# A change to a kernel

A Trainium2 kernel in raw Bass. Each change is traced through the code before it is run; then its result is given, and at the end why.

## The inputs

From the reference program:

~~~python
D_MODEL = 1024
BATCH = 1
SEQ = 256
DEPTH = 2
N_A_LAYERS = (DEPTH + 1) // 2
N_C_LAYERS = DEPTH // 2
D_FF = 4 * D_MODEL
EPS = 1e-6
NEG = -1e30
CONV_WIDTH = D_MODEL // 2
CONV_GROUPS = 8
CONV_K = 3
MLA_HEADS = 8
MLA_NOPE = 64
MLA_ROPE = 32
MLA_V = 64
MLA_KV_RANK = 256
MLA_Q_RANK = 3 * MLA_KV_RANK
ROPE_THETA = 10000.0
MLA_Q_BLOCK = 128
A_IN = 3 * CONV_WIDTH + MLA_Q_RANK + MLA_KV_RANK + MLA_ROPE
A_MIX = CONV_WIDTH + MLA_HEADS * MLA_V
NSA_HEADS = 16
NSA_GROUPS = 4
NSA_REP = NSA_HEADS // NSA_GROUPS
NSA_DH = 64
CMP_LEN = 32
CMP_STRIDE = 16
SLC_LEN = 64
N_SEL = 16
WINDOW = 512
NSA_Q_BLOCK = 32
FORCE_BONUS = 1e4
KV_W = NSA_GROUPS * NSA_DH
C_MIX = NSA_HEADS * NSA_DH
C_IN = C_MIX + 6 * KV_W + 3 * NSA_HEADS
CHUNK = 64
N_META = 16
PAD_FRONT = 128 - N_META
Q_BLOCK = 128
NORM_EPS = 1e-6
NEG_INF = -1e30
A_HEADS = 8
A_DIM = 64
IDX_HEADS = 8
IDX_DIM = 64
IDX_SCALE = (IDX_DIM ** -0.5) * (IDX_HEADS ** -0.5)
TOPK_MAX = 256
B_HEADS = 4
B_DK = 64
B_DV = 128
def setup_inputs(seed=0):
    out = dict(first_inputs(seed))
    for name, value in second_inputs(seed + 1).items():
        if name != "x":
            out[name + "_2"] = value
    return out
def setup_inputs(seed=0):
    import zlib
    import numpy as np
    out = dict(_drawn_inputs(seed))
    spreads = {}
    factors = {'a_q_norm': 6.515,
     'a_kv_norm': 4.178,
     'c_cmp_pe_k': 8.0,
     'rel_bias_2': 8.0,
     'norm_g_2': 3.895,
     'final_g_2': 2.878,
     'gla_gate_b_2': 5.421}
    for name, (base, spread) in spreads.items():
        noise = np.random.default_rng([zlib.crc32(name.encode()), seed]).standard_normal(out[name].shape)
        drawn = base * np.exp(spread * noise) if base else spread * noise
        out[name] = __import__('jax').numpy.asarray(drawn.astype(out[name].dtype))
    for name, factor in factors.items():
        out[name] = (out[name] * factor).astype(out[name].dtype)
    return out
~~~

## The kernel

This version passes the check below. Parts that the changes do not touch are left out, as marked.

~~~python
from collections import namedtuple
from contextlib import ExitStack
import numpy as np
import concourse.bass as bass
from concourse import mybir
F32 = mybir.dt.float32
F32R = mybir.dt.float32r
ALU = mybir.AluOpType
ACT = mybir.ActivationFunctionType
AX = mybir.AxisListType
P = 128
SEQ, D = 256, 1024
KD = D // P
# ... lines 14 to 21 left out
MLA_H, MLA_NOPE, MLA_ROPE, MLA_QD = 8, 64, 32, 96
CONV_W = 512
Q_RANK, KV_RANK = 768, 256
NSA_H, NSA_G, NSA_R, DH = 16, 4, 4, 64
CMP_LEN, CMP_STRIDE = 32, 16
N_CMP = (SEQ - CMP_LEN) // CMP_STRIDE + 1
# ... lines 28 to 32 left out
GLA_H, DK, DV = 4, 64, 128
# ... lines 34 to 44 left out
X1 = slice(META, TT)
# ... lines 46 to 77 left out
def weight_plan():
    plan = Plan()
    def feature_major(group, name, lead, col_sets, rows=None, n_rows=None, together=False, per=1):
# ... lines 81 to 87 left out
        for m, cols in enumerate(col_sets):
# ... lines 89 to 102 left out
    def spans(start, n):
        return [range(start + P * i, start + P * i + P) for i in range(n)]
    def mlp(layer):
        plan.align(HALF)
        def up(j):
            feature_major(("up", layer, j), "mlp_w1", layer, spans(P * FF_STEP * j, FF_STEP), n_rows=D,
                          together=j == 0, per=2)
# ... lines 110 to 117 left out
    o3 = 3 * CONV_W
    o4 = o3 + Q_RANK
    o5 = o4 + KV_RANK
    feature_major(("a_cq",), "a_w_in", 0, spans(o3, 6), n_rows=D, together=True)
# ... lines 122 to 134 stand in the diff
    feature_major(("c_zk",), "c_w_in", 0, spans(kv, 4) + spans(kv + 512, 2) + spans(kv + 1024, 2), n_rows=D, together=True)
    token_major("c_v", "c_w_in", 0, list(range(kv + 768, kv + 1024)) + list(range(kv + 1280, kv + 1536)), D)
    feature_major(("c_gates",), "c_w_in", 0, [range(kv + 1536, kv + 1536 + 48)], n_rows=D)
    def c_queries(m):
        feature_major(("c_q", m), "c_w_in", 0, [spans(0, 8)[m]], n_rows=D, together=True)
# ... lines 140 to 197 left out
    at = 0
# ... lines 199 to 209 left out
        at, n = PARAMS[name]
# ... lines 211 to 227 left out
def constants():
# ... lines 229 to 238 left out
    cos, sin = np.ones((P, SEQ)), np.zeros((P, SEQ))
# ... lines 240 to 242 left out
    swap = np.zeros((P, P))
    src = i.copy()
    src[64:80], src[80:96] = i[80:96], i[64:80]
    swap[src, i] = 1.0
# ... lines 247 to 257 left out
def constants_2():
# ... lines 259 to 288 left out
    swap = np.zeros((P, P))
# ... lines 290 to 304 left out
    at, places = 0, {}
# ... lines 306 to 312 left out
        at, n = places[name]
        out[:a.shape[0], at:at + n] = a
    return out
class Evacuations:
    def __init__(self):
        self.bank, self.done, self.before = {}, {}, {}
        self.n = {"dve": 0, "act": 0}
    def stage(self, banks, products):
        last = {}
        for i, (group, by, *place) in enumerate(products):
            b = place[0] if place else banks[i % len(banks)]
            self.n[by] += 1
            self.bank[group], self.done[group] = b, (by + "_evac", self.n[by])
            self.before[group] = last.get(b)
            last[b] = group
        return self
def evacuation_plan():
    def of(name, n, by):
# ... lines 331 to 339 stand in the diff
            + [(("c_q", m), "dve", 6 + m % 2) for m in range(2, KD)])
    aq, ak, kd, att = of("b_aq", 4, dve), of("b_ak", 4, dve), of("g_kd", N_CH - 1, act), of("g_att", N_CH, dve)
    gates = [(name, m) for name in ("b_gb", "b_ga") for m in range(4)]
    e.stage((2, 0, 4, 5, 3, 1, 6), of("b_small", 1, dve) + of("b_iq", 4, dve) + aq[0:2] + of("g_gate", 2, dve)
            + of("b_iw", 1, dve) + of("b_dist", 2, act) + aq[2:4] + of("g_q", 2, dve) + of("g_k", 2, dve) + of("g_v", 3, act)
# ... lines 345 to 352 stand in the diff
               at("e_dk", 2, "dve", 2), at("r_att", 2, "dve", 0), at("r_out", 1, "act", 5), at("e_dk", 3, "dve", 3), at("r_att", 3, "dve", 1),
               at("r_out", 2, "act", 4), at("r_out", 3, "act", 5)]
            + [at("e_dv", i, "act", (6, 7, 3)[i]) for i in range(3)] + [at("r_mean", h, "dve", 2) for h in range(GLA_H)]
# ... lines 356 to 381 left out
class Signals:
# ... lines 383 to 385 left out
        self.plan, self.banks = plan, banks
    def product(self, *group):
        name, value = self.plan.done[group]
        return self.all[name], value
    def emptied(self, *group):
        name, value = self.banks.done[group]
        return self.all[name], value
class Tiles:
    def __init__(self, nc, ctx, n_c1, n_c2, places, places2):
        def sb(name, shape, where=ctx, dtype=F32):
            return where.enter_context(nc.sbuf_tensor(name, shape, dtype))
        self.places, self.places2 = places, places2
        self.psum = ctx.enter_context(nc.psum_tensor("psum", [P, 8 * 512], F32))
# ... lines 399 to 403 left out
        self.ones = sb("ones", [P, P])
        self.zero_one = sb("zero_one", [P, 2])
        self.xT = sb("residual", [P, KD, TT])
        self.h_high = sb("operand_high", [P, KD, TT], dtype=F32R)
        self.h_low = sb("operand_low", [P, KD, TT], dtype=F32R)
        self.sq = sb("squares", [P, KD, TT])
        self.mT = sb("branch_out", [P, KD, TT])
        self.cols = sb("norm_columns", [P, 8])
# ... lines 412 to 420 left out
        with ExitStack() as first:
            self.con = sb("constants", [P, n_c1 - P], first)
            with ExitStack() as own:
                self.a_qn = sb("a_cq", [P, 6, SEQ], own)
                self.a_kvn = sb("a_ckv", [P, 2, SEQ], own)
                self.a_kr = sb("a_kr", [P, SEQ], own)
                self.a_conv = sb("a_conv", [P, 4, SEQ + 2], own)
                self.a_yc = sb("a_y", [P, 4, SEQ], own)
                self.a_c_high = sb("a_c_high", [P, KD, SEQ], own, F32R)
                self.a_c_low = sb("a_c_low", [P, KD, SEQ], own, F32R)
                self.a_qT = sb("a_q", [P, MLA_H, SEQ], own)
# ... lines 432 to 437 stand in the diff
                with ExitStack() as blocks:
                    self.c_zT = sb("c_z", [64, 2, NSA_G, SEQ], blocks)
                self.c_y_low = sb("c_y_low", [P, KD, SEQ], own, F32R)
# ... lines 441 to 499 left out
            self.y_low = sb("y_low", [P, KD, SEQ], own, F32R)
# ... lines 501 to 514 left out
    def bank(self, b, n=1):
        return self.psum[:, 512 * b:512 * (b + n)]
    def const(self, name):
        at, n = self.places[name]
        return self.con[:, at:at + n]
    def const2(self, name):
        at, n = self.places2[name]
        return self.con2[:, at:at + n]
    def param(self, name):
        at, n = PARAMS[name]
        return self.par[:, at:at + n]
class Order:
    def __init__(self, engine, sem):
        self.engine, self.sem, self.n = engine, sem, 0
    def step(self, ins):
        ins.then_inc(self.sem, 1)
        self.n += 1
    def after(self):
        self.engine.wait_ge(self.sem, self.n)
# ... lines 534 to 536 left out
A_UNITS, C_UNITS = MLA_H, 2 * NSA_H
# ... lines 538 to 543 left out
PRE = {name: n for n, name in enumerate(PRE_BANK)}
MIX = {name: n for n, name in enumerate(("c", "ab", "cd"))}
POST_BANK = {"a": 2, "mlp0": 1, "c": 2, "mlp1": 1}
POST = {name: n for n, name in enumerate(POST_BANK)}
PARTS = ((0, 1), (2, 3), (4, 5), (6,), (7,))
# ... lines 549 to 554 stand in the diff
GATE_AT = (0, 1, 2, 3, 4, 5, 6, 7)
def place_of(banks, m):
    n = m // 2 if m < KD - 2 else m - 3
    return banks[n], slice((m % 2) * SEQ, (m % 2 + 1) * SEQ) if m < KD - 2 else slice(0, SEQ)
def sync_program(nc, t, s, weights, out_d, n_chunks):
# ... lines 560 to 568 left out
    for n in range(2):
        sp.wait_ge(s.final_scaled, 2 * n + 2)
        sp.dma_start(out_d[:, 4 * n:4 * n + 4], t.sq[:, 4 * n:4 * n + 4, X1]).then_inc(s.result_written, 16)
    sp.wait_ge(s.result_written, 32)
class WeightRounder:
    def __init__(self, nc, t, s, plan):
        self.nc, self.t, self.s, self.plan, self.n = nc, t, s, plan, 0
    def upto(self, halves):
        nc, t, s = self.nc, self.t, self.s
        arrived = (s.chunk_arrived_0, s.chunk_arrived_1, s.chunk_arrived_2)
        while self.n < min(halves, self.plan.halves):
# ... lines 580 to 584 left out
            nc.scalar.copy(t.w_high[:, n % SPLITS, :], raw).then_inc(s.weights_rounded, 1)
            self.n += 1
    def behind(self, *group):
        self.upto(self.plan.consumed[group] + SPLITS)
    def beyond(self, group, n):
        self.upto(self.plan.consumed_by(self.plan.end[group] + n) + SPLITS)
def scalar_program(nc, t, sig, x_d, params_d, const_d, const2_d):
    act, s = nc.scalar, sig.s
    bank = t.bank
    weights = WeightRounder(nc, t, s, sig.plan)
    own = Order(act, s.act_order)
    evacuated = [0]
    def emptied(ins, *group):
        evacuated[0] += 1
        assert sig.banks.done[group] == ("act_evac", evacuated[0]), group
        ins.then_inc(s.act_evac, 1)
    def bank_of(*group):
        return bank(sig.banks.bank[group])
    def wait_product(*group):
        weights.behind(*group)
        act.wait_ge(*sig.product(*group))
    def pairs(b, n=2):
        return b[:, 0:n * SEQ].rearrange("p (m n) -> p m n", m=n)
    def root(sums, width, y, tmp):
        own.step(act.activation(tmp, sums, ACT.Ln, bias=t.zero_one[:, 1:2], scale=1.0 / width))
        own.after()
        return act.activation(y, tmp, ACT.Exp, scale=-0.5)
    def pre_square(k, toks):
        act.activation(t.sq[:, k:k + 2, toks], t.xT[:, k:k + 2, toks], ACT.Square).then_inc(s.pre_squared, 1)
# ... lines 614 to 638 left out
    def out_project(norm, n):
        for m in range(KD):
            if m < KD - 1:
                weights.behind("out", n, m)
            if m in PART_OF:
                act.wait_ge(*sig.product("out", n, m))
                post_square(PARTS[PART_OF[m]], bank(OUT_BANKS[PART_OF[m]]))
        post_root(norm)
    def mlp(layer, gain, before, last):
# ... lines 648 to 650 left out
        def up(j):
            half = j % 2
            for pair in range(2):
# ... lines 654 to 658 left out
                act.activation(hidden[:, half, mine, :], relu[:, half, mine, :], ACT.Square).then_inc(s.hidden_squared, 1)
                if j >= 2 and pair == 0:
                    act.wait_ge(*sig.product("down", layer, j - 2, KD - 1))
                act.wait_ge(s.hidden_squared, n)
                act.copy(high[:, half, mine, :], hidden[:, half, mine, :]).then_inc(s.hidden_rounded, 1)
# ... lines 664 to 668 left out
        for m in range(KD):
            if m < KD - 2:
                weights.behind("down", layer, FF_STEPS - 1, m)
            if m in PART_OF:
                act.wait_ge(*sig.product("down", layer, FF_STEPS - 1, m))
                post_square(PARTS[PART_OF[m]], bank(DOWN_BANKS[PART_OF[m]]))
        post_root(norm)
    def causal_units(first, units, bufs, head_out, between=None, turned_too=None):
        raw, prob, turned, stat = bufs
        for i in range(units + 4):
            if between is not None:
                between(i)
            if i < units:
                act.wait_ge(s.unit_topped, first + i + 1)
                if i >= PROBS:
                    act.wait_ge(s.unit_turned, first + i - PROBS + 1)
# ... lines 685 to 689 left out
            if 0 <= u < units:
                act.wait_ge(s.unit_turned, first + u + 1)
                if u >= TURNED:
                    act.wait_ge(s.unit_weighed, first + u - TURNED + 1)
                if turned_too is not None:
                    turned_too(u)
                act.copy(turned[:, u % TURNED, :], bank(2 + u % 2)[:, 0:3 * P]).then_inc(s.unit_copied, 1)
            if i >= 4:
                head_out(i - 4)
    def mixer_a():
        def ready(k):
            act.wait_ge(s.x_loaded_0 if k < 4 else s.x_loaded_1, 16)
        def room(k):
            weights.upto(k + 2 if k < 4 else sig.plan.consumed_by(6 * (k - 3)) + SPLITS)
# ... lines 704 to 745 stand in the diff
        weights.behind("c_zk")
        wait_product("c_v")
        wait_columns("c")
# ... lines 749 to 761 left out
        def between(i):
# ... lines 763 to 771 left out
        def turned_too(u):
            g, tile = u // 8, u % 8 - CMP_UNIT
            if tile in (0, 1):
                act.copy(t.c_pct[:, g, tile, :], bank(2 + u % 2)[:, CMP_COLS:CMP_COLS + P]).then_inc(s.c_cmp_copied, 1)
        def head_out(u):
            if u % 4 == 3:
                act.wait_ge(s.unit_weighed, C_FIRST + u + 1)
                act.copy(t.c_y_high[:, u // 4, :], bank(4 + u // 4 % 2)[:, 0:SEQ]).then_inc(s.y_rounded, 1)
# ... lines 780 to 792 left out
    def head_square(h, toks):
        act.activation(t.sq[:, GLA_H + h, toks], t.sq[:, h, toks], ACT.Square).then_inc(s.norm_squared, 1)
    def head_root(kind, first, h, toks, tmp):
        act.wait_ge(s.norm_summed, first + h + 1)
        sums = bank_of(kind + "_norm", h)[:, 0:toks.stop - toks.start]
        root(sums, DV, t.sq[:, GLA_H + h, toks], t.mT[:, tmp + h, toks]).then_inc(s.norm_root, 1)
    def mixer_ab():
# ... lines 800 to 846 left out
        def head_out(h):
# ... lines 848 to 892 left out
        for i in range(DSA_H + 5):
            if i in GATE_AT:
                n = GATE_AT.index(i)
                name, src, m = gates[n]
# ... lines 897 to 919 left out
        gain = t.param("norm_g")[:, 8:16]
# ... lines 921 to 1013 left out
        gain = t.param("final_g")
# ... lines 1015 to 1051 left out
    def behind(self, *group):
        self.upto(self.plan.consumed[group] + SPLITS)
    def beyond(self, group, n):
        self.upto(self.plan.consumed_by(self.plan.end[group] + n) + SPLITS)
def vector_program(nc, t, sig):
    dve, s = nc.vector, sig.s
    bank = t.bank
    weights = WeightSplitter(nc, t, s, sig.plan)
    own = Order(dve, s.dve_order)
    evacuated = [0]
    def emptied(ins, *group):
        evacuated[0] += 1
        assert sig.banks.done[group] == ("dve_evac", evacuated[0]), group
        ins.then_inc(s.dve_evac, 1)
    def bank_of(*group):
        return bank(sig.banks.bank[group])
    def wait_product(*group):
        weights.behind(*group)
        dve.wait_ge(*sig.product(*group))
    def pairs(b, n=2):
        return b[:, 0:n * SEQ].rearrange("p (m n) -> p m n", m=n)
    def newton(sums, width, y, tmp):
        own.step(dve.scalar_tensor_tensor(tmp, sums, width * EPS, y, ALU.add, ALU.mult))
        own.after()
        own.step(dve.scalar_tensor_tensor(tmp, tmp, -0.5 / width, y, ALU.mult, ALU.mult))
        own.after()
        return dve.scalar_tensor_tensor(y, tmp, 1.5, y, ALU.add, ALU.mult)
# ... lines 1079 to 1085 left out
    def first_lows(norm, gain, toks, add, room=None):
# ... lines 1087 to 1117 left out
    def add_x(k):
        rstd = t.sq[:, KD - 2, X1]
# ... lines 1120 to 1123 left out
    def scaled(dst, src, rows, n):
        rstd = t.mT[rows, 0, X1]
        return dve.tensor_tensor(dst, src, rstd if n is None else rstd[:, None, :].to_broadcast([rows.stop - rows.start, n, SEQ]), ALU.mult)
    def out_project(norm, n, gain):
        for m in range(KD):
            if m < KD - 1:
                weights.behind("out", n, m)
            if m in PART_OF:
                post_part(norm, PART_OF[m], bank(OUT_BANKS[PART_OF[m]]), gain)
        post_newton(norm)
    def mlp(layer, gain_pre, gain, before, last):
        hidden, relu, high, low = t.mlp[layer]
# ... lines 1136 to 1140 left out
        rstd = t.mT[:, 0, X1][:, None, :].to_broadcast([P, 2, SEQ])
# ... lines 1142 to 1163 left out
    def causal_units(first, units, bufs, bias, slope, gate, low, between=None):
        raw, prob, turned, stat = bufs
        def row_weights(u):
            dve.wait_ge(s.unit_exped, first + u + 1)
            own.step(dve.reciprocal(stat[:, u % PROBS, 4:6], stat[:, u % PROBS, 2:4]))
        def biased(u):
            scores = bank(u % 2)[:, 0:3 * P]
            dve.wait_ge(s.unit_scored, first + u + 1)
            if u >= RAWS:
                dve.wait_ge(s.unit_exped, first + u - RAWS + 1)
# ... lines 1174 to 1178 left out
        def tops(u):
            dve.wait_ge(s.unit_biased, first + u + 1)
# ... lines 1181 to 1206 left out
    def y_low(n, k, toks, src):
        dve.wait_ge(s.y_rounded, n)
        dve.tensor_tensor(t.h_low[:, k, toks], src, t.h_high[:, k, toks].bitcast(F32), ALU.subtract).then_inc(s.y_low, 1)
    def mixer_a():
        gain = t.param("norm_mix_pre")[:, 0:8]
        def room(k):
            weights.upto(k + 2 if k < 4 else sig.plan.consumed_by(6 * (k - 3)) + SPLITS)
        first_lows("a", gain, X1, lambda k: None, room)
# ... lines 1215 to 1260 stand in the diff
                    continue
                ins = dve.scalar_tensor_tensor(t.a_yc[:, m, :], src, w, t.a_yc[:, m, :], ALU.mult, ALU.add)
                if k == 1:
                    own.step(ins)
# ... lines 1265 to 1310 stand in the diff
        first_lows("c", gain, X1, add_x)
        last = ("down", 0, FF_STEPS - 1, KD - 1)
        weights.beyond(last, 8 * (KD - 4))
        pre_newton("c", X1)
        dve.wait_ge(*sig.product("c_zk"))
        for g in range(2):
            view, dst = pairs(bank_of("c_z", g)), t.c_zT[:, g].rearrange("p (m h) t -> p m h t", h=2)
# ... lines 1318 to 1321 left out
        for j, emb in enumerate(("pe_k", "pe_v")):
            for half in range(2):
                src = t.c_zT[:, j, :, 16 * half:16 * half + 16 * N_CMP].rearrange("p g (n l) -> p g n l", l=16)
                place = t.param(emb)[0:64, None, None, 16 * half:16 * half + 16].to_broadcast([64, NSA_G, N_CMP, 16])
                dve.tensor_tensor(t.c_blk[64 * half:64 * half + 64, j], src, place, ALU.add).then_inc(s.c_blocks, 1)
        dve.wait_ge(s.c_zeroed, 5)
        for g in range(2):
            view = pairs(bank_of("c_k", g))
# ... lines 1330 to 1338 left out
        dve.wait_ge(*sig.product("c_gates", 0))
        emptied(dve.tensor_tensor(t.mT[0:48, 2, X1], bank_of("c_gates", 0)[0:48, 0:SEQ], t.mT[0:48, 0, X1], ALU.mult), "c_gates", 0)
        weights.behind("c_gates", 0)
        def queries(m):
            dve.wait_ge(*sig.product("c_q", m))
            emptied(dve.scalar_tensor_tensor(t.c_qT[:, m, :], bank_of("c_q", m)[:, 0:SEQ], DH ** -0.5,
                                             t.mT[:, 0, X1], ALU.mult, ALU.mult), "c_q", m)
            weights.behind("c_q", m)
        queries(0)
        for j, which in enumerate("kv"):
            dve.wait_ge(*sig.product("c_hid", which))
# ... lines 1350 to 1368 left out
        dve.tensor_copy(t.c_hv4[:, :, :, 0:N_CMP],
                        t.c_gel[:, 1, :].rearrange("p (g n) -> p g n", g=NSA_G)[:, :, None, :]
                        .to_broadcast([64, NSA_G, NSA_R, N_CMP])).then_inc(s.c_hid_out, 1)
        queries(1)
        def compressed():
            dve.wait_ge(s.c_projected, 2)
            src = bank_of("c_kc", 0)[0:64, 0:60].rearrange("p (g n) -> p g n", g=NSA_G)
# ... lines 1376 to 1406 left out
        def between(i):
# ... lines 1408 to 1418 left out
        def low(u):
            if u % 4 == 3:
                dve.wait_ge(s.y_rounded, 8 + u // 4 + 1)
                dve.tensor_tensor(t.c_y_low[:, u // 4, :], bank(4 + u // 4 % 2)[:, 0:SEQ], t.c_y_high[:, u // 4, :].bitcast(F32),
                                  ALU.subtract).then_inc(s.y_low, 1)
# ... lines 1424 to 1426 left out
    def head_scale(kind, first, h, toks, tmp):
        rstd, w = t.sq[:, GLA_H + h, toks], toks.stop - toks.start
# ... lines 1429 to 1437 left out
    def mixer_ab():
        dve.wait_ge(s.constants_2_loaded, 16)
        gain, rstd = t.param("norm_g")[:, 0:8], t.mT[:, 0, T2]
# ... lines 1441 to 1452 left out
        def queries(m):
            dve.wait_ge(*sig.product("b_aq", m))
            emptied(dve.tensor_tensor(t.b_aq[:, m, :], bank_of("b_aq", m)[:, 0:TT], rstd, ALU.mult), "b_aq", m)
        def keys(m):
            dve.wait_ge(*sig.product("b_ak", m))
            dve.tensor_tensor(t.b_akz[0:64, 2 * m, :], bank_of("b_ak", m)[0:64, 0:TT], rstd[0:64], ALU.mult)
            emptied(dve.tensor_tensor(t.b_akz[64:128, 2 * m + 1, :], bank_of("b_ak", m)[64:128, 0:TT], rstd[64:128], ALU.mult), "b_ak", m)
# ... lines 1460 to 1669 left out
        gain, rstd = t.param("norm_g")[:, 8:16], t.mT[:, 0, X1]
# ... lines 1671 to 1723 left out
        def keys(m):
            dve.wait_ge(*sig.product("e_dk", m))
            emptied(dve.tensor_tensor(t.e_dk[:, m, :], bank_of("e_dk", m)[:, 0:TT], t.mT[:, 0, T2], ALU.mult), "e_dk", m)
# ... lines 1727 to 1788 left out
        def low(k, src):
            dve.wait_ge(s.y_rounded, 24 + k + 1)
            dve.tensor_tensor(t.y_low[:, k, :], src, t.y_high[:, k, :].bitcast(F32), ALU.subtract).then_inc(s.y_low, 1)
# ... lines 1792 to 1837 left out
        rstd = t.mT[:, 0, X1]
# ... lines 1839 to 1853 left out
        self.at, self.have = 0, 0
    def take(self, n=1):
# ... lines 1856 to 1863 left out
        cols = slice(k * P, (k + n) * P)
        return self.t.w_high[:, half % SPLITS, cols], self.t.w_low[:, half % SPLITS, cols]
    def finished(self, ins, *group):
        if group:
            assert self.plan.end[group] == self.at, group
        if self.at in self.plan.half_end:
            ins.then_inc(self.s.half_done, 1)
        elif group:
            ins.then_inc(self.s.part_done, 1)
def tensor_program(nc, t, sig):
    pe, s, plan = nc.tensor, sig.s, sig.plan
    bank = t.bank
    w = WeightReader(nc, t, s, plan)
    def matmul(out, lhs, rhs, start, stop):
        return pe.matmul(out, lhs, rhs, start=start, stop=stop, skip_group_check=True)
    def multiply(out, weight, x, start, stop):
        (wh, wl), (xh, xl) = weight, x
        matmul(out, wh, xh, start, False)
        matmul(out, wh, xl, False, False)
        return matmul(out, wl, xh, False, stop)
    def operand(ks, toks):
        return [(t.h_high[:, k, toks], t.h_low[:, k, toks]) for k in ks]
    def wait_free(*group):
        before = sig.banks.before[group]
        if before is not None:
            pe.wait_ge(*sig.emptied(*before))
    def wait_emptied(name, n):
        for i in range(n):
            pe.wait_ge(*sig.emptied(name, i))
# ... lines 1893 to 1895 left out
        for i, first, rows in tiles:
# ... lines 1897 to 1901 left out
    def product(out, xs, group=(), before=None):
        for k, x in enumerate(xs):
            if before is not None:
                before(k)
            weight = w.take()
            ins = multiply(out, weight, x, k == 0, k == len(xs) - 1)
            w.finished(ins, *(group if k == len(xs) - 1 else ()))
    def project(name, n_tiles, xs, width, before=None):
        per = 512 // width
        for g in range((n_tiles + per - 1) // per):
            wait_free(name, g)
            b = bank(sig.banks.bank[name, g])
            n = min(per, n_tiles - g * per)
            for m in range(n):
                product(b[:, m * width:(m + 1) * width], xs, (name, g) if m == n - 1 else (), before)
# ... lines 1917 to 1922 left out
    def project_tokens(name, xs, firsts, n_cols, before=None):
        for i in range(len(firsts)):
            wait_free(name, i)
        per = (n_cols + P - 1) // P
# ... lines 1927 to 1937 left out
        ins = matmul(bank(PRE_BANK[norm])[:, 0:toks.stop - toks.start], t.ones[:, :], t.sq[:, k, toks], k == 0, k == KD - 2)
# ... lines 1939 to 1947 left out
    def post_stats(norm, m):
        if m < KD - 2:
            pe.wait_ge(s.post_paired, 3 * POST[norm] + m // 2 + 1)
        else:
            pe.wait_ge(s.post_squared, len(PARTS) * POST[norm] + PART_OF[m] + 1)
        ins = matmul(bank(POST_BANK[norm])[:, 0:SEQ], t.ones[:, :], t.sq[:, m, X1], m == 0, m == KD - 1)
        if m == KD - 1:
            ins.then_inc(s.post_summed, 1)
    def end_branch(norm):
        post_stats(norm, KD - 1)
        keep_clock(0, 8)
    def out_project(norm, n):
        def late(k):
            if k == KD - 2:
                post_stats(norm, KD - 2)
# ... lines 1963 to 1969 left out
    def mlp(layer):
        norm = "mlp" + str(layer)
        _, _, high, low = t.mlp[layer]
# ... lines 1973 to 2009 left out
    def causal_units(first, units, queries, keys, values, out_of, between=None, scored_too=None, turned_too=None):
        def scores(u):
            if u >= 2:
                pe.wait_ge(s.unit_biased, first + u - 1)
# ... lines 2014 to 2018 left out
        def turn(u):
            if u >= 2:
                pe.wait_ge(s.unit_copied, first + u - 1)
            if turned_too is not None:
                turned_too(u)
            pe.wait_ge(s.unit_weighted, first + u + 1)
# ... lines 2025 to 2028 left out
        def weigh(u):
            out, opens, closes = out_of(u)
            v0, v1 = values(u)
            pe.wait_ge(s.unit_copied, first + u + 1)
# ... lines 2033 to 2045 left out
    def mixer_a():
        hk = operand(range(KD), X1)
        products_together(("a_cq",), [(bank(m // 2)[:, (m % 2) * SEQ:(m % 2 + 1) * SEQ], m % 2 == 0) for m in range(6)],
# ... lines 2049 to 2082 stand in the diff
        pe.wait_ge(s.a_k_spread_act, 1)
# ... lines 2084 to 2098 stand in the diff
        products_together(("c_zk",), [(bank(sig.banks.bank[place])[:, m * SEQ:(m + 1) * SEQ], m == 0) for place in places for m in range(2)],
                          hk, first_ready("c", X1, (3, 5, 7)))
        pre_stats("c", KD - 2, X1)
        project_tokens("c_v", hk, (0, P), 512)
# ... lines 2103 to 2128 left out
        def compress():
# ... lines 2130 to 2132 left out
            pe.matmul(bank(7)[0:64, 0:60], t.param("w2_k")[0:64], t.c_gel[:, 0, :], start=True, stop=True).then_inc(s.c_projected, 1)
# ... lines 2134 to 2137 left out
        def scored_too(u):
# ... lines 2139 to 2147 left out
            for tile in range(2):
                for j in (2 * g, 2 * g + 1):
                    first = CMP_COLS + NSA_R * N_CMP * tile + 2 * N_CMP * (j % 2)
# ... lines 2151 to 2172 left out
        def between(i):
            if i < 24:
                query_part(2 + i // 4, 2 * (i % 4))
            if i == 1:
                compress()
            if i in C_OUT_AT:
                out_part(C_OUT_AT[i])
        def out_of(u):
# ... lines 2181 to 2196 left out
        def last_rows(k):
            if k == KD - 1:
                pe.wait_ge(s.y_low, 16)
        def late(k):
            if k == KD - 2:
                post_stats("c", KD - 2)
# ... lines 2203 to 2257 left out
        hk = operand(range(KD), T2)
# ... lines 2259 to 2263 left out
        def unit(name, m, before=None):
# ... lines 2265 to 2401 left out
        hk, hq = operand(range(KD), T2), operand(range(KD), X1)
# ... lines 2403 to 2523 left out
        def late(k):
            if k == KD - 2:
                final_stats(KD - 2)
# ... lines 2527 to 2575 left out
        sig = Signals(nc, ctx, plan, evacuation_plan())
# ... lines 2577 to 2597 left out
        "weights": pack_weights(a, plan.tiles),
# ... lines 2599 to 2610 left out
~~~

## The check

Each version is built for the chip and then run in the instruction-level simulator with its race detector on. The run must end, and the outputs must be finite and agree with the reference within bounds. A version can fail by a data race, a semaphore race, a deadlock, NaN or inf, wrong values, a read of memory that it has not written, or a refusal by the build. The simulator fills memory that was never written with NaN and refuses most reads of bytes that still belong to an earlier tile.

## Change 1, to the kernel above

~~~diff
--- before.py
+++ after.py
@@ -122,13 +122,17 @@
     feature_major(("a_ckv",), "a_w_in", 0, spans(o4, 2), n_rows=D, per=2)
     feature_major(("a_kr",), "a_w_in", 0, [range(o5, o5 + MLA_ROPE)], n_rows=D)
     feature_major(("a_gc",), "a_w_in", 0, spans(CONV_W, 4), n_rows=D, per=2)
-    feature_major(("a_u",), "a_w_in", 0, spans(2 * CONV_W, 4), n_rows=D, per=2)
-    feature_major(("a_gb",), "a_w_in", 0, spans(0, 4), n_rows=D, per=2)
+    def pair_of(name, first, g):
+        feature_major((name, g), "a_w_in", 0, spans(first + 2 * P * g, 2), n_rows=D, together=True)
+    pair_of("a_u", 2 * CONV_W, 0)
     feature_major(("a_q",), "a_w_q_up", 0, [range(MLA_QD * h, MLA_QD * h + MLA_QD) for h in range(MLA_H)],
                   n_rows=Q_RANK, per=2)
     feature_major(("a_k",), "a_w_kv_up", 0, [[P * h + i for h in (2 * j, 2 * j + 1) for i in range(64)]
                                              for j in range(4)], n_rows=KV_RANK, per=2)
     token_major("a_v", "a_w_kv_up", 0, [P * h + 64 + i for h in range(8) for i in range(64)], KV_RANK)
+    pair_of("a_u", 2 * CONV_W, 1)
+    pair_of("a_gb", 0, 0)
+    pair_of("a_gb", 0, 1)
     feature_major(("out", 0), "a_w_out", 0, spans(0, 8), n_rows=D)
     mlp(0)
     kv = NSA_H * DH
@@ -331,9 +335,14 @@
         return [((name, i), by[i % len(by)]) for i in range(n)]
     dve, act = ["dve"], ["act"]
     e = Evacuations()
-    e.stage(range(6), of("a_cq", 3, dve) + of("a_ckv", 1, dve) + of("a_kr", 1, dve)
-            + of("a_gc", 2, dve) + of("a_u", 2, dve) + of("a_gb", 2, dve) + of("a_swap", 1, dve)
-            + of("a_q", 4, ["dve", "act"]) + of("a_rope", 4, dve) + of("a_k", 2, dve) + of("a_v", 2, act))
+    def at(name, i, by, b):
+        return (name, i), by, b
+    e.stage((), [at("a_cq", i, "dve", i) for i in range(3)]
+            + [at("a_ckv", 0, "dve", 3), at("a_kr", 0, "dve", 4), at("a_gc", 0, "dve", 5), at("a_gc", 1, "dve", 0),
+               at("a_swap", 0, "dve", 1), at("a_u", 0, "dve", 2),
+               at("a_q", 0, "dve", 3), at("a_q", 1, "act", 4), at("a_rope", 0, "dve", 0), at("a_q", 2, "dve", 5), at("a_rope", 1, "dve", 1),
+               at("a_q", 3, "act", 7), at("a_rope", 2, "dve", 2), at("a_k", 0, "dve", 4), at("a_rope", 3, "dve", 3), at("a_k", 1, "dve", 5),
+               at("a_v", 0, "act", 6), at("a_v", 1, "act", 7), at("a_u", 1, "dve", 6), at("a_gb", 0, "dve", 7), at("a_gb", 1, "dve", 6)])
     e.stage((2, 0, 4, 5, 3, 1), of("c_z", 2, dve) + of("c_k", 2, dve) + of("c_v", 2, act)
             + [(("c_gates", 0), "dve", 6), (("c_q", 0), "dve", 2), (("c_hid", 0), "dve", 4), (("c_hid", 1), "dve", 5),
                (("c_gates_turned", 0), "act", 6), (("c_q", 1), "dve", 3), (("c_kc", 0), "dve", 7), (("c_vc", 0), "dve", 7)]
@@ -345,8 +354,6 @@
             + [kd[0], att[0], kd[1], att[1], ak[0], kd[2], att[2], kd[3], att[3], att[4], ak[1]] + of("g_new", N_CH - 1, dve)
             + ak[2:4] + of("g_out", GLA_H, act) + of("b_av", 3, act) + of("g_norm", GLA_H, dve)
             + [(gate, "dve", (3, 5)[n % 2]) for n, gate in enumerate(gates)])
-    def at(name, i, by, b):
-        return (name, i), by, b
     e.stage((2, 3, 4, 5, 7, 0, 1), of("r_q", 1, dve) + of("e_dq", 2, dve) + of("r_k", 2, dve) + of("r_swap_q", 1, dve)
             + of("r_swap_k", 2, dve) + of("r_v", 3, act)
             + [at("e_dk", 0, "dve", 2), at("r_att", 0, "dve", 0), at("e_dk", 1, "dve", 7), at("r_att", 1, "dve", 1), at("r_out", 0, "act", 4),
@@ -432,6 +439,7 @@
                 self.a_kT = sb("a_k", [P, MLA_H, SEQ], own)
                 self.a_val = sb("a_v", [P, 2, MLA_H * 64], own)
                 self.a_tmp = sb("a_tmp", [P, MLA_H, SEQ], own)
+                self.a_rope = sb("a_rope", [P, MLA_H, SEQ], own)
                 self.a_units = units("a", own)
             self.mlp[0] = mlp(0)
             with ExitStack() as own:
@@ -549,6 +557,7 @@
 PART_OF = {part[-1]: n for n, part in enumerate(PARTS)}
 OUT_BANKS, DOWN_BANKS, FINAL_BANKS = (6, 7, 4, 5, 3), (4, 5, 6, 7, 3), (0, 1, 2, 3, 4)
 UP_BANKS = 3
+A_WOVEN, A_WOVEN_TO = 6, 8
 CMP_UNIT, CMP_COLS, CMP_N = 2, 3 * P, 2 * NSA_R * N_CMP
 C_OUT_AT = {25: 0, 26: 1, 27: 2, 28: 3, 29: 4, 30: 5, 33: 6}
 STICK_OUT = ((6, slice(0, SEQ)), (6, slice(SEQ, 2 * SEQ)), (7, slice(0, SEQ)), (4, slice(0, SEQ)))
@@ -704,42 +713,49 @@
         act.wait_ge(s.params_loaded, 16)
         round_first("a", t.param("norm_mix_pre")[:, 0:8], X1, ready, room)
         weights.behind("a_cq")
+        for i in range(3):
+            act.wait_ge(*sig.emptied("a_cq", i))
+        act.activation(t.sq[:, 0:6, 0:SEQ], t.a_qn[:, :, :], ACT.Square).then_inc(s.inner_squared, 1)
+        act.wait_ge(*sig.emptied("a_ckv", 0))
+        act.activation(t.sq[:, 6:8, 0:SEQ], t.a_kvn[:, :, :], ACT.Square).then_inc(s.inner_squared, 1)
         weights.behind("a_ckv", 0)
         weights.behind("a_kr", 0)
-        weights.behind("a_gc", 1)
-        def inner_norm(i, src, k0, n_t, width):
-            act.activation(t.sq[:, 0:n_t, 0:SEQ], src[:, :, :], ACT.Square).then_inc(s.inner_squared, 1)
-            act.wait_ge(s.inner_summed, i + 1)
-            root(bank(6)[:, 0:SEQ], width, t.mT[:, 3, 0:SEQ], t.mT[:, 4, 0:SEQ]).then_inc(s.inner_root, 1)
-            for k in range(k0, k0 + n_t):
-                act.wait_ge(s.inner_scaled, k + 1)
-                act.copy(t.a_c_high[:, k, :], src[:, k - k0, :]).then_inc(s.inner_rounded, 1)
-        for i in range(3):
-            act.wait_ge(*sig.emptied("a_cq", i))
-        inner_norm(0, t.a_qn, 0, 6, Q_RANK)
-        weights.behind("a_u", 1)
-        act.wait_ge(*sig.emptied("a_ckv", 0))
-        inner_norm(1, t.a_kvn, 6, 2, KV_RANK)
-        weights.behind("a_gb", 1)
+        weights.behind("a_gc", 0)
+        act.wait_ge(s.inner_summed, 2)
+        for i, width in enumerate((Q_RANK, KV_RANK)):
+            root(bank(6)[:, SEQ * i:SEQ * i + SEQ], width, t.mT[:, 3 + i, 0:SEQ], t.mT[:, 5 + i, 0:SEQ]).then_inc(s.inner_root, 1)
+        for k in range(KD):
+            if k == 4:
+                weights.behind("a_gc", 1)
+            src = t.a_qn[:, k, :] if k < 6 else t.a_kvn[:, k - 6, :]
+            act.wait_ge(s.inner_scaled, k + 1)
+            act.copy(t.a_c_high[:, k, :], src).then_inc(s.inner_rounded, 1)
         act.wait_ge(s.a_k_roped, 1)
         act.copy(t.a_kT[64:96, 0:MLA_H // 2, :],
                  t.a_kr[64:96, None, :].to_broadcast([32, MLA_H // 2, SEQ])).then_inc(s.a_k_spread_act, 1)
-        for g in (1, 3):
-            wait_product("a_q", g)
-            emptied(act.copy(t.a_qT[0:MLA_QD, 2 * g:2 * g + 2, :], pairs(bank_of("a_q", g)[0:MLA_QD])), "a_q", g)
+        weights.behind("a_u", 0)
+        for g in range(4):
+            weights.behind("a_q", g)
+            if g % 2:
+                act.wait_ge(*sig.product("a_q", g))
+                emptied(act.copy(t.a_qT[0:MLA_QD, 2 * g:2 * g + 2, :], pairs(bank_of("a_q", g)[0:MLA_QD])), "a_q", g)
         for g in range(2):
             weights.behind("a_k", g)
         wait_product("a_v")
         for i in range(2):
             emptied(act.copy(t.a_val[:, i, :], bank_of("a_v", i)), "a_v", i)
-        act.wait_ge(*sig.emptied("a_gb", 1))
-        for k in range(4):
-            act.copy(t.h_high[:, k, X1], t.a_yc[:, k, :]).then_inc(s.y_rounded, 1)
+        def between(i):
+            if 1 <= i <= A_WOVEN_TO:
+                weights.beyond(("a_v",), A_WOVEN * i)
+            if i in (7, 9):
+                act.wait_ge(*sig.emptied("a_gb", (i - 7) // 2))
+                for k in (i - 7, i - 6):
+                    act.copy(t.a_c_high[:, k, :], t.a_yc[:, k, :]).then_inc(s.y_rounded, 1)
         def head_out(u):
             if u % 2:
                 act.wait_ge(s.unit_weighed, u + 1)
-                act.copy(t.h_high[:, 4 + u // 2, X1], bank(4 + u // 2 % 2)[:, 0:SEQ]).then_inc(s.y_rounded, 1)
-        causal_units(0, A_UNITS, t.a_units, head_out)
+                act.copy(t.a_c_high[:, 4 + u // 2, :], bank(4 + u // 2 % 2)[:, 0:SEQ]).then_inc(s.y_rounded, 1)
+        causal_units(0, A_UNITS, t.a_units, head_out, between)
         out_project("a", 0)
     def mixer_c():
         round_first("c", t.param("norm_mix_pre")[:, 8:16], X1, x_added("mlp0"), room_beyond(("down", 0, FF_STEPS - 1, KD - 1), 8))
@@ -1215,46 +1231,63 @@
         pre_newton("a", X1)
         rstd, both = t.mT[:, 0, X1], t.mT[:, 2, X1]
         own.step(dve.tensor_tensor(both, rstd, rstd, ALU.mult))
-        weights.behind("a_cq")
-        wait_product("a_cq")
+        dve.wait_ge(*sig.product("a_cq"))
         for g in range(3):
             emptied(scaled(t.a_qn[:, 2 * g:2 * g + 2, :], pairs(bank_of("a_cq", g)), slice(0, P), 2), "a_cq", g)
-        wait_product("a_ckv", 0)
+        weights.behind("a_cq")
+        dve.wait_ge(*sig.product("a_ckv", 0))
         emptied(scaled(t.a_kvn[:, 0:2, :], pairs(bank_of("a_ckv", 0)), slice(0, P), 2), "a_ckv", 0)
-        wait_product("a_kr", 0)
+        weights.behind("a_ckv", 0)
+        dve.wait_ge(*sig.product("a_kr", 0))
         emptied(scaled(t.a_kr[64:96, :], bank_of("a_kr", 0)[0:MLA_ROPE, 0:SEQ], slice(0, MLA_ROPE), None), "a_kr", 0)
+        weights.behind("a_kr", 0)
         own.after()
-        for g in range(2):
-            wait_product("a_gc", g)
+        def gate_in(g):
+            dve.wait_ge(*sig.product("a_gc", g))
             emptied(dve.tensor_tensor(t.a_tmp[:, 2 * g:2 * g + 2, :], pairs(bank_of("a_gc", g)),
                                       both[:, None, :].to_broadcast([P, 2, SEQ]), ALU.mult), "a_gc", g)
-        def inner_norm(i, src, k0, n_t, gain, width):
-            rstd = t.mT[:, 3, 0:SEQ]
-            def low(k):
-                dve.wait_ge(s.inner_rounded, k0 + k + 1)
-                dve.tensor_tensor(t.a_c_low[:, k0 + k, :], src[:, k, :], t.a_c_high[:, k0 + k, :].bitcast(F32),
-                                  ALU.subtract).then_inc(s.inner_low, 1)
+        gate_in(0)
+        weights.behind("a_gc", 0)
+        for i, width in enumerate((Q_RANK, KV_RANK)):
             dve.wait_ge(s.inner_root, i + 1)
-            own.step(newton(bank(6)[:, 0:SEQ], width, rstd, t.mT[:, 4, 0:SEQ]))
-            own.after()
-            for k in range(n_t):
-                dve.scalar_tensor_tensor(src[:, k, :], src[:, k, :], gain[:, k:k + 1], rstd,
-                                         ALU.mult, ALU.mult).then_inc(s.inner_scaled, 1)
-                if k:
-                    low(k - 1)
-            low(n_t - 1)
-        inner_norm(0, t.a_qn, 0, 6, t.param("a_q_norm"), Q_RANK)
+            own.step(newton(bank(6)[:, SEQ * i:SEQ * i + SEQ], width, t.mT[:, 3 + i, 0:SEQ], t.mT[:, 5 + i, 0:SEQ]))
+        def inner(k):
+            return t.a_qn[:, k, :] if k < 6 else t.a_kvn[:, k - 6, :]
+        def inner_low(k):
+            dve.wait_ge(s.inner_rounded, k + 1)
+            dve.tensor_tensor(t.a_c_low[:, k, :], inner(k), t.a_c_high[:, k, :].bitcast(F32), ALU.subtract).then_inc(s.inner_low, 1)
+        own.after()
+        dve.wait_ge(s.params_loaded, 16)
+        gains = t.param("a_q_norm"), t.param("a_kv_norm")
+        for k in range(KD):
+            gain = gains[0][:, k:k + 1] if k < 6 else gains[1][:, k - 6:k - 5]
+            dve.scalar_tensor_tensor(inner(k), inner(k), gain, t.mT[:, 3 if k < 6 else 4, 0:SEQ], ALU.mult, ALU.mult).then_inc(s.inner_scaled, 1)
+            if k:
+                inner_low(k - 1)
+            if k == 5:
+                gate_in(1)
+                weights.behind("a_gc", 1)
+        inner_low(KD - 1)
+        cos, sin, R = t.const("rope_cos"), t.const("rope_sin"), slice(64, 96)
+        dve.wait_ge(s.constants_loaded, 16)
+        dve.wait_ge(s.rot_turned, 1)
+        emptied(dve.tensor_tensor(t.a_qT[R, 0, :], bank_of("a_swap", 0)[R, 0:SEQ], sin[R, :], ALU.mult), "a_swap", 0)
+        own.step(dve.tensor_tensor(t.a_kr[R, :], t.a_kr[R, :], cos[R, :], ALU.mult))
+        own.after()
+        dve.tensor_tensor(t.a_kr[R, :], t.a_kr[R, :], t.a_qT[R, 0, :], ALU.add).then_inc(s.a_k_roped, 1)
+        dve.wait_ge(s.a_k_roped, 1)
+        dve.tensor_copy(t.a_kT[R, MLA_H // 2:MLA_H, :],
+                        t.a_kr[R, None, :].to_broadcast([32, MLA_H // 2, SEQ])).then_inc(s.a_k_spread_dve, 1)
         dve.wait_ge(s.a_padded, 1)
         dve.wait_ge(*sig.emptied("a_gc", 1))
-        for g in range(2):
-            wait_product("a_u", g)
+        cw = t.param("a_conv_w")
+        def conv_in(g):
+            dve.wait_ge(*sig.product("a_u", g))
             emptied(dve.tensor_tensor(t.a_conv[:, 2 * g:2 * g + 2, 2:2 + SEQ], pairs(bank_of("a_u", g)), t.a_tmp[:, 2 * g:2 * g + 2, :],
                                       ALU.mult), "a_u", g)
-        inner_norm(1, t.a_kvn, 6, 2, t.param("a_kv_norm"), KV_RANK)
-        cw = t.param("a_conv_w")
-        dve.wait_ge(*sig.emptied("a_u", 1))
-        for k in range(3):
-            for m in range(4):
+            dve.wait_ge(*sig.emptied("a_u", g))
+        def convolve(k, ms):
+            for m in ms:
                 src, w = t.a_conv[:, m, k:k + SEQ], cw[:, 4 * k + m:4 * k + m + 1]
                 if k == 0:
                     own.step(dve.tensor_scalar(t.a_yc[:, m, :], src, w, None, ALU.mult))
@@ -1265,46 +1298,68 @@
                 else:
                     ins.then_inc(s.a_convolved, 1)
             own.after()
-        dve.wait_ge(s.a_conv_scaled, 4)
-        for g in range(2):
-            wait_product("a_gb", g)
+        def gate_out(g):
             y = t.a_yc[:, 2 * g:2 * g + 2, :]
+            dve.wait_ge(*sig.product("a_gb", g))
+            dve.wait_ge(s.a_conv_scaled, 2 * g + 2)
             emptied(dve.tensor_tensor(y, pairs(bank_of("a_gb", g)), y, ALU.mult), "a_gb", g)
-        cos, sin, R = t.const("rope_cos"), t.const("rope_sin"), slice(64, 96)
-        dve.wait_ge(s.constants_loaded, 16)
-        dve.wait_ge(s.rot_turned, 1)
-        emptied(dve.tensor_tensor(t.a_tmp[R, 0, :], bank_of("a_swap", 0)[R, 0:SEQ], sin[R, :], ALU.mult), "a_swap", 0)
-        own.step(dve.tensor_tensor(t.a_kr[R, :], t.a_kr[R, :], cos[R, :], ALU.mult))
-        own.after()
-        dve.tensor_tensor(t.a_kr[R, :], t.a_kr[R, :], t.a_tmp[R, 0, :], ALU.add).then_inc(s.a_k_roped, 1)
-        dve.wait_ge(s.a_k_roped, 1)
-        dve.tensor_copy(t.a_kT[R, MLA_H // 2:MLA_H, :],
-                        t.a_kr[R, None, :].to_broadcast([32, MLA_H // 2, SEQ])).then_inc(s.a_k_spread_dve, 1)
-        for g in range(4):
-            weights.behind("a_q", g)
-            if g % 2 == 0:
-                wait_product("a_q", g)
-                emptied(dve.tensor_copy(t.a_qT[0:MLA_QD, 2 * g:2 * g + 2, :], pairs(bank_of("a_q", g)[0:MLA_QD])), "a_q", g)
-        for pair in range(MLA_H // 2):
+        conv_in(0)
+        weights.behind("a_u", 0)
+        def queries(g):
+            dve.wait_ge(*sig.product("a_q", g))
+            emptied(dve.tensor_copy(t.a_qT[0:MLA_QD, 2 * g:2 * g + 2, :], pairs(bank_of("a_q", g)[0:MLA_QD])), "a_q", g)
+        def rope(pair):
             heads = slice(2 * pair, 2 * pair + 2)
             view, q = pairs(bank_of("a_rope", pair)[R]), t.a_qT[R, heads, :]
             dve.wait_ge(s.rot_turned, 2 + pair)
-            emptied(dve.tensor_tensor(t.a_tmp[R, heads, :], view, sin[R, None, :].to_broadcast([32, 2, SEQ]), ALU.mult), "a_rope", pair)
+            emptied(dve.tensor_tensor(t.a_rope[R, heads, :], view, sin[R, None, :].to_broadcast([32, 2, SEQ]), ALU.mult), "a_rope", pair)
             own.step(dve.tensor_tensor(q, q, cos[R, None, :].to_broadcast([32, 2, SEQ]), ALU.mult))
             own.after()
-            dve.tensor_tensor(q, q, t.a_tmp[R, heads, :], ALU.add).then_inc(s.a_q_roped, 1)
-        for g in range(2):
-            wait_product("a_k", g)
+            dve.tensor_tensor(q, q, t.a_rope[R, heads, :], ALU.add).then_inc(s.a_q_roped, 1)
+        def keys(g):
+            dve.wait_ge(*sig.product("a_k", g))
             heads = t.a_kT[0:64, 4 * g:4 * g + 4, :].rearrange("p (m h) t -> p m h t", h=2)
             dve.tensor_copy(heads[:, :, 0, :], pairs(bank_of("a_k", g)[0:64]))
             emptied(dve.tensor_copy(heads[:, :, 1, :], pairs(bank_of("a_k", g)[64:128])), "a_k", g)
+        queries(0)
+        weights.behind("a_q", 0)
+        convolve(0, (0, 1))
+        convolve(1, (0, 1))
+        weights.behind("a_q", 1)
+        rope(0)
+        queries(2)
+        weights.behind("a_q", 2)
+        rope(1)
+        weights.behind("a_q", 3)
+        rope(2)
+        keys(0)
+        weights.behind("a_k", 0)
+        rope(3)
+        keys(1)
+        weights.behind("a_k", 1)
+        convolve(2, (0, 1))
         weights.behind("a_v")
-        for k in range(4):
-            y_low(k + 1, k, X1, t.a_yc[:, k, :])
+        def between(i):
+            if 1 <= i <= A_WOVEN_TO:
+                weights.beyond(("a_v",), A_WOVEN * i)
+            if i == 3:
+                conv_in(1)
+            if i in (4, 5, 6):
+                convolve(i - 4, (2, 3))
+            if i == 6:
+                gate_out(0)
+            if i == 8:
+                gate_out(1)
+            if i in (7, 9):
+                for k in (i - 7, i - 6):
+                    low_of(2 + k if k < 2 else 3 + k, k, t.a_yc[:, k, :])
+        def low_of(n, k, src):
+            dve.wait_ge(s.y_rounded, n)
+            dve.tensor_tensor(t.a_c_low[:, k, :], src, t.a_c_high[:, k, :].bitcast(F32), ALU.subtract).then_inc(s.y_low, 1)
         def low(u):
             if u % 2:
-                y_low(4 + u // 2 + 1, 4 + u // 2, X1, bank(4 + u // 2 % 2)[:, 0:SEQ])
-        causal_units(0, A_UNITS, t.a_units, t.const("causal"), None, None, low)
+                low_of((1, 4, 7, 8)[u // 2], 4 + u // 2, bank(4 + u // 2 % 2)[:, 0:SEQ])
+        causal_units(0, A_UNITS, t.a_units, t.const("causal"), None, None, low, between)
         out_project("a", 0, t.param("norm_mix_post")[:, 0:8])
     def mixer_c():
         gain = t.param("norm_mix_pre")[:, 8:16]
@@ -2049,34 +2104,58 @@
                           hk, first_ready("a", X1, (3, 5, 6, 7)))
         project("a_ckv", 2, hk, SEQ)
         project("a_kr", 1, hk, SEQ)
-        project("a_gc", 4, hk, SEQ)
-        def inner_stats(i, n_t):
+        def gate_in(g):
+            wait_free("a_gc", g)
+            for i in range(2):
+                product(bank(sig.banks.bank["a_gc", g])[:, SEQ * i:SEQ * i + SEQ], hk, ("a_gc", g) if i else ())
+        gate_in(0)
+        for i, first, n_t in ((0, 0, 6), (1, 6, 2)):
             pe.wait_ge(s.inner_squared, i + 1)
             for k in range(n_t):
-                ins = matmul(bank(6)[:, 0:SEQ], t.ones[:, :], t.sq[:, k, 0:SEQ], k == 0, k == n_t - 1)
+                ins = matmul(bank(6)[:, SEQ * i:SEQ * i + SEQ], t.ones[:, :], t.sq[:, first + k, 0:SEQ], i == 0 and k == 0, k == n_t - 1)
             ins.then_inc(s.inner_summed, 1)
-        inner_stats(0, 6)
-        project("a_u", 4, hk, SEQ)
-        pe.wait_ge(s.inner_scaled, 1)
-        inner_stats(1, 2)
-        project("a_gb", 4, hk, SEQ)
+        gate_in(1)
         wait_free("a_swap", 0)
         pe.wait_ge(s.constants_loaded, 16)
         pe.wait_ge(*sig.emptied("a_kr", 0))
         pe.wait_ge(s.a_zeroed, 1)
         pe.matmul(bank(sig.banks.bank["a_swap", 0])[:, 0:SEQ], t.const("rope_swap")[0:MLA_QD, :], t.a_kr[0:MLA_QD, :],
                   start=True, stop=True).then_inc(s.rot_turned, 1)
+        def conv_part(name, g, k, i):
+            if (k, i) == (0, 0):
+                wait_free(name, g)
+            ins = multiply(bank(sig.banks.bank[name, g])[:, SEQ * i:SEQ * i + SEQ], w.take(), hk[k], (k, i) == (0, 0), k == KD - 1)
+            w.finished(ins, *((name, g) if (k, i) == (KD - 1, 1) else ()))
+        for k in range(KD):
+            conv_part("a_u", 0, k, 0)
+            conv_part("a_u", 0, k, 1)
         inner = [(t.a_c_high[:, k, :], t.a_c_low[:, k, :]) for k in range(KD)]
         pe.wait_ge(s.inner_low, 6)
-        project("a_q", 8, inner[0:6], SEQ)
-        wait_emptied("a_q", 4)
-        for pair in range(4):
+        def queries(g):
+            wait_free("a_q", g)
+            for i in range(2):
+                product(bank(sig.banks.bank["a_q", g])[:, SEQ * i:SEQ * i + SEQ], inner[0:6], ("a_q", g) if i else ())
+        def swap(pair):
             wait_free("a_rope", pair)
+            pe.wait_ge(*sig.emptied("a_q", pair))
             pe.matmul(bank(sig.banks.bank["a_rope", pair]), t.const("rope_swap")[0:MLA_QD, :],
                       t.a_qT[0:MLA_QD, 2 * pair:2 * pair + 2, :].rearrange("p h t -> p (h t)"),
                       start=True, stop=True).then_inc(s.rot_turned, 1)
+        def keys(g):
+            wait_free("a_k", g)
+            for i in range(2):
+                product(bank(sig.banks.bank["a_k", g])[:, SEQ * i:SEQ * i + SEQ], inner[6:8], ("a_k", g) if i else ())
+        queries(0)
+        queries(1)
+        swap(0)
+        queries(2)
+        swap(1)
+        queries(3)
+        swap(2)
         pe.wait_ge(s.inner_low, 8)
-        project("a_k", 4, inner[6:8], SEQ)
+        keys(0)
+        swap(3)
+        keys(1)
         project_tokens("a_v", inner[6:8], (0, P), 512)
         pe.wait_ge(s.a_q_roped, 4)
         pe.wait_ge(s.identity_loaded, 16)
@@ -2084,15 +2163,31 @@
         pe.wait_ge(s.a_k_spread_dve, 1)
         wait_emptied("a_k", 2)
         wait_emptied("a_v", 2)
+        woven = [(name, g, k, i) for name, g in (("a_u", 1), ("a_gb", 0), ("a_gb", 1)) for k in range(KD) for i in range(2)]
+        def between(i):
+            for part in woven[A_WOVEN * i:A_WOVEN * i + A_WOVEN]:
+                conv_part(*part)
         def out_of(u):
             if u % 2 == 0 and u >= 4:
-                pe.wait_ge(s.y_low, 4 + (u - 4) // 2 + 1)
+                pe.wait_ge(s.y_low, (1, 4)[(u - 4) // 2])
             half = slice(64 * (u % 2), 64 * (u % 2) + 64)
             return bank(4 + u // 2 % 2)[half, 0:SEQ], True, True
         causal_units(0, A_UNITS, lambda u: t.a_qT[0:MLA_QD, u, :], lambda u: t.a_kT[0:MLA_QD, u, :],
-                     lambda u: (t.a_val[:, 0, 64 * u:64 * u + 64], t.a_val[:, 1, 64 * u:64 * u + 64]), out_of)
-        pe.wait_ge(s.y_low, 8)
-        out_project("a", 0)
+                     lambda u: (t.a_val[:, 0, 64 * u:64 * u + 64], t.a_val[:, 1, 64 * u:64 * u + 64]), out_of, between)
+        def last_rows(k):
+            if k == 0:
+                pe.wait_ge(s.y_low, 7)
+            if k == KD - 1:
+                pe.wait_ge(s.y_low, 8)
+        def late(k):
+            if k == KD - 2:
+                post_stats("a", KD - 2)
+        for m in range(KD):
+            b, cols = place_of(OUT_BANKS, m)
+            product(bank(b)[:, cols], inner, ("out", 0, m), last_rows if m == 0 else late if m == KD - 1 else None)
+            if m in (3, 5, 6):
+                post_stats("a", {3: 0, 5: 2, 6: 4}[m])
+        end_branch("a")
     def mixer_c():
         hk = operand(range(KD), X1)
         places = [(name, g) for name in ("c_z", "c_k") for g in range(2)]
~~~

### Trace

1. Hunks in order.
 - Weight plan: `a_u` and `a_gb` become pairs `(name, g)` with `together=True`. `a_u 0` stays early; `a_u 1`, `a_gb 0`, `a_gb 1` move behind `a_v`.
 - Evacuation plan: explicit banks 0 to 7 for mixer a; `at` is defined earlier.
 - Tiles: new `a_rope`, `[P, 8, 256]` fp32, 8 KiB per partition.
 - Constants `A_WOVEN, A_WOVEN_TO = 6, 8`.
 - ScalarE: both squares up front, two roots from halves of bank 6, `between` woven into the units, y written to `a_c_high`.
 - VectorE: the same split, k-rope temporary in `a_qT[R, 0]`, convolution halves, `low_of` into `a_c_low`.
 - TensorE: stats in halves of bank 6, interleaved queries and swaps, 48 woven parts, output product from `inner`.

2. Do evacuation counts match the `emptied` asserts? The plan's dve entries run cq 0-2, ckv, kr, gc0, gc1, swap, u0, q0, rope0, q2, rope1, rope2, k0, rope3, k1, u1, gb0, gb1. The vector code gives cq, ckv, kr, `gate_in(0)`, `gate_in(1)` at k == 5, swap, `conv_in(0)`, `queries(0)`, `rope(0)`, `queries(2)`, `rope(1)`, `rope(2)`, `keys(0)`, `rope(3)`, `keys(1)`, then u1 at i=3, gb0 at i=6, gb1 at i=8. These are equal. Act entries q1, q3, v0, v1 are equal too. With `place` always given, the empty `banks` tuple is never indexed.

3. Bank reuse on TensorE. gc1 (0) follows cq0, swap (1) cq1, u0 (2) cq2, q0 (3) ckv, q1 (4) kr, rope0 (0) gc1, q2 (5) gc0, rope1 (1) swap, rope2 (2) u0, k0 (4) q1, rope3 (3) q0, k1 (5) q2. Each has a `wait_free` on its predecessor. q3 and v1 share 7, ordered through `wait_free("a_v", 1)`. v0 in bank 6 has no predecessor in the plan, but the norm sums live there. Their last reader is the second `newton`, and `pe.wait_ge(s.inner_low, 8)` comes later on VectorE than that read, so v0 is safe.

4. Has_written in bank 6. For i=0, k=0 start is true; for i=1 start is `i == 0 and k == 0`, so false. The PSUM page of the Trainium skill says the first flag clears the whole bank, so columns 256:512 are overwritten by their first matmul and then accumulate. `conv_part` starts only at (0, 0), same reasoning: (0, 1) overwrites. The two sums are right.

5. Who touches bank 6 together? ScalarE waits `inner_summed, 2`, so TensorE is done. After the first `inner_root`, VectorE runs `newton` on columns 0:256 while ScalarE may run the second Ln on columns 256:512. Both are reads, and nothing orders them. The PSUM page warns that two engines reading one bank and quadrant collide on silicon. The bytes are disjoint and neither is written, so no byte race exists; whether the simulator counts read against read is not shown. This remains open as a risk.

6. Weight supply. `dve.wait_ge(*sig.product("a_cq"))` now stands before `weights.behind("a_cq")`. `room(6)` has split up to `consumed_by(18) + SPLITS`, and the product needs 48 tiles. In mixer c, `beyond(last, 32)` is enough before a wait for the 64 tiles of `c_zk`, so SPLITS spans at least about 32 tiles; 18 + 32 covers 48. The later waits of 16 tiles (ckv, gc1, u0) each follow a `behind` of the previous group. No starvation.

7. Woven parts: 48 parts, six per trip. Trip 0 does parts 0-5, trip 2 12-17 (finishing u1 at part 15, starting gb0), trip 5 30-35 (gb0 ends at 31, gb1 begins at 32), trip 7 ends at 47. gb1 waits for u1 emptied, done by VectorE at i=3, whose product came from trip 2. `gate_out(0)` at i=6 needs part 31 from trip 5; `gate_out(1)` at i=8 needs part 47 from trip 7. `beyond(("a_v",), 6 * i)` at i needs tiles used by trip i-1. Tile order k, then i, is that of a `together` group of two.

8. y numbering. ScalarE runs `between(i)` first, `head_out(i - 4)` last: head 4 at i=5 (1), yc 0,1 at i=7 (2,3), head 5 at i=7 (4), yc 2,3 at i=9 (5,6), head 6 at i=9 (7), head 7 at i=11 (8). `low_of` waits 2+k for k<2, 3+k for k 2,3, and (1, 4, 7, 8) for heads: equal. `out_of` waits 1 for unit 4 and 4 for unit 6, the lows that read banks 4 and 5. The VectorE loop body is left out; its lag for `low` and `tops` is not printed. If `tops` lagged `between` by a trip, `between(7)` would circle with ScalarE's wait for unit 6; the printed lines do not show such a lag.

9. Overwrites of `a_c_high` and `a_c_low`. The readers are the a_q, a_k and a_v products and, for `a_c_high`, VectorE's `inner_low`. The first write, head 4, follows `unit_weighed`, later on TensorE than those products and its waits for `inner_low`; yc copies follow `emptied("a_gb", ...)`, later still. `a_c_low` is written after `y_rounded`. The woven parts still need `h_high`, and y no longer goes there.

10. Output product. m=0, k=0 waits `y_low` 7, k=7 waits 8. Bank 6 was emptied by gb1 before `y_low` 5, bank 7 by gb0, bank 4 by low 7, bank 5 by low 8. Bank 2 for stats was copied out before the last weigh. `mlp[0]` is allocated after a's `own` closes, so it may lie over `a_c_high`; its hidden writes wait for an up product that TensorE completes after this one in program order.

11. Convolution and temporaries. `convolve(0)`, `(1)` and `(2)` are separated by `own.after`. `a_convolved` reaches 2 before the units and 4 at i=6; `gate_out(0)` asks for scaled 2 after all four were issued, so even a producer waiting for 4 would satisfy it. That producer is left out. `a_tmp[2:4]` must live until i=3; rope now uses `a_rope`, written before it is read. `a_qT[R, 0]` is written and read for the k-rope, and `queries(0)` rewrites it only after `dve.wait_ge(s.a_k_roped, 1)`.

12. `t.sq` 6:8 is squared after ckv is emptied, past `pre_newton`. `mT` 3 to 6 are written by ScalarE's root, then refined after `inner_root`; the gain loop follows `own.after`. Operands start at matching quadrants (64). The space total cannot be formed; growth is 8 KiB in one phase.

13. Weighing. The counts, banks and waits agree throughout. The riskiest new access is the y write into `a_c_high`, closed by `act.wait_ge(*sig.emptied("a_gb", (i - 7) // 2))` and `act.wait_ge(s.unit_weighed, u + 1)`. The unordered pair of reads in bank 6 is the first candidate for a fault, then a cycle in the unseen VectorE loop. A pass is the likelier forecast.

Verdict before the run: it passes the check (chance of passing: 66 in 100).

### Result

The version failed with a data race.

~~~text
PsumBankConflict: PSUM bank conflict (core 0): DVE READ(psum) and the earlier Activation READ(psum) both use PSUM bank 6, partitions 0-31, and nothing orders them: the earlier instruction is Activation instruction #41 and engine DVE is only synchronized with Activation instructions through #40.
Prior Instruction I-414 : ACT Activation out=[dt.float32@branch_out_set+1632:[[2176, 128], [1, 256]]] in=[dt.float32@psum_set+3328:[[4096, 128], [1, 256]], dt.float32@zero_one_set+1:[[2, 128], [1, 1]], 0.00390625, 0] func=ActivationFunctionType.Ln  update:S[act_order]++1
Current Instruction I-10474 : DVE TensorScalarPtr wait:S[inner_root]>=1 out=[dt.float32@branch_out_set+1360:[[2176, 128], [1, 256]]] in=[dt.float32@psum_set+3072:[[4096, 128], [1, 256]], 0.000768, dt.float32@branch_out_set+816:[[2176, 128], [1, 256]]] op0=AluOpType.add reverse0=False op1=AluOpType.mult reverse1=False apply_transpose=False is_tensor_scalar_addr=False is_scalar_tensor_tensor=True is_tensor_tensor_scan=False negate_second_output=False  update:S[dve_order]++1
~~~

## Trying a fix

Step 5 found this fault: I-10474 is the first `newton`, reading `psum` from 3072 after `inner_root` reaches 1, and I-414, Activation #41, is the second root's Ln at 3328. Both lie in bank 6. VectorE must wait for both roots.

~~~diff
--- before.py
+++ after.py
@@ -1250,5 +1250,5 @@
         weights.behind("a_gc", 0)
         for i, width in enumerate((Q_RANK, KV_RANK)):
-            dve.wait_ge(s.inner_root, i + 1)
+            dve.wait_ge(s.inner_root, 2)
             own.step(newton(bank(6)[:, SEQ * i:SEQ * i + SEQ], width, t.mT[:, 3 + i, 0:SEQ], t.mT[:, 5 + i, 0:SEQ]))
         def inner(k):
~~~

Both Ln reads precede the second `inner_root` increment through `own.after`, so the first `newton` now starts when ScalarE has left bank 6. No cycle arises: the second root waits only for `inner_summed` 2 and for no `newton`. No count or space changes. What remains is a second fault hidden behind this one, in the woven units or the left-out convolution scaler. Chance of passing: 77 in 100.

The patched version passed the check.

The pass confirms that VectorE's first `newton` now starts behind both Ln reads; no second fault appeared, and the patched version was not run on a chip. This cures the fault: the pair is ordered, not hidden. It gives up the overlap of the first `newton` with the second root. The forecast's "waits only for `inner_summed` 2" is not exact: `root` also waits for its own Ln by `own.after()`.

## Why change 1 failed

Two engines that access one PSUM bank and quadrant need an order between them, reads against reads and disjoint columns included. The PSUM page of the Trainium skill measured ScalarE-read with VectorE-read as raising `PSUM_COLLISION` with mostly wrong data. Before the change, ScalarE's `act.wait_ge(s.inner_scaled, k + 1)` stood between the two roots, and VectorE raised that only after its first `newton`.

The trace in hindsight. Step 5 found the exact pair and the missing order, then left it open because "whether the simulator counts read against read is not shown". The statement of the check does not settle that, but a race detector is on and the PSUM page names reads against reads as a collision, so the pair should have been weighed as the likely failure. Step 5's "so no byte race exists" weighed bytes where the rule is bank × quadrant. Step 13 then ranked a pass above it, and its "The counts, banks and waits agree throughout" is false for bank 6, where no wait orders the pair.

The printed code was enough. The old code gave a second protection on TensorE: the second root waited for `inner_summed` 2, whose matmuls followed `pe.wait_ge(s.inner_scaled, 1)`. The change moved ScalarE's waits behind both roots and removed TensorE's, and no step listed either.

Step 13's other candidate, a cycle in the VectorE unit loop, did not occur: the patched version keeps those lines and passes. Step 3's claim about bank 6 stands too, since `inner_low` 8 still comes after both `newton` calls.

To carry over. When a change packs two results into one PSUM bank or drops a wait between two stages, check every pair of engines on that bank and quadrant for an order, reads against reads and disjoint columns included.
